# A change to a kernel

A Trainium2 kernel in raw Bass. Each change is traced through the code before it is run; then its result is given, and at the end why.

## The inputs

From the reference program:

~~~python
D_MODEL = 1024
BATCH = 1
SEQ = 512
DEPTH = 2
D_MIX = D_MODEL
W_CONV = D_MIX // 4
W_GLA = D_MIX // 4
W_MLA = D_MIX // 4
W_CFM = D_MIX // 4
SC_WIDTH = 3
GLA_HEADS = 4
GLA_DV = W_GLA // GLA_HEADS
GLA_DK = GLA_DV // 2
GLA_LOWRANK = 16
GLA_TAU = 16.0
GLA_CHUNK = 64
MLA_HEADS = 4
MLA_V_DIM = W_MLA // MLA_HEADS
MLA_NOPE = 64
MLA_ROPE = 32
MLA_Q_RANK = 256
MLA_KV_RANK = 128
ROPE_BASE = 10000.0
Q_BLOCK = 128
CFM_WIDTH = 31
D_FF = 2816
FFN_CONV_WIDTH = 3
DN_ALPHA = (2.0 * DEPTH) ** 0.25
DN_BETA = (8.0 * DEPTH) ** -0.25
EPS = 1e-5
SPLIT_SIZES = (
    W_CONV, W_CONV, W_CONV,
    GLA_HEADS * GLA_DK, GLA_HEADS * GLA_DK, W_GLA, W_GLA,
    GLA_LOWRANK, GLA_LOWRANK,
    MLA_Q_RANK, MLA_KV_RANK, MLA_ROPE,
    2 * W_CFM,
)
D_IN = sum(SPLIT_SIZES)
DEPTH_2 = 1
CTX_LEN = 256
GRID_W = 64
MIX_W = 2 * D_MODEL
SSD_HEADDIM = 64
SSD_W = 3 * MIX_W // 4
SSD_HEADS = SSD_W // SSD_HEADDIM
SSD_GROUPS = 4
SSD_HPG = SSD_HEADS // SSD_GROUPS
SSD_STATE = 128
def setup_inputs(seed=0):
    out = dict(first_inputs(seed))
    for name, value in second_inputs(seed + 1).items():
        if name != "x":
            out[name + "_2"] = value
    return out
def setup_inputs(seed=0):
    import zlib
    import numpy as np
    out = dict(_drawn_inputs(seed))
    spreads = {}
    factors = {'b_gla_a': 8.0,
     'g_gla_head': 6.704,
     'g_mla_q': 6.305,
     'g_mla_kv': 4.272,
     'g_cfm_ln': 5.17,
     'b_cfm_ln': 4.92,
     'g_branch': 3.417,
     'ctx_2': 7.158,
     'c_ctx_2': 8.0,
     'b_mod_2': 2.88,
     'norm1_w_2': 5.312,
     'norm2_w_2': 3.384,
     'conv_b_2': 21.996,
     'd_skip_2': 35.232,
     'ssd_norm_w_2': 6.205,
     'pool_scale_2': 2.799,
     'router_b_2': 6.975,
     'b1_2': 24.877,
     'b2_2': 64.0,
     'final_norm_w_2': 8.148}
    for name, (base, spread) in spreads.items():
        noise = np.random.default_rng([zlib.crc32(name.encode()), seed]).standard_normal(out[name].shape)
        drawn = base * np.exp(spread * noise) if base else spread * noise
        out[name] = jnp.asarray(drawn.astype(out[name].dtype))
    for name, factor in factors.items():
        out[name] = (out[name] * factor).astype(out[name].dtype)
    return out
~~~

## The kernel

This version passes the check below. Parts that the changes do not touch are left out, as marked.

~~~python
from contextlib import ExitStack
import numpy as np
import concourse.bass as bass
from concourse import mybir
P = 128
T = 512
TB = T // P
D = 1024
KD = D // P
DEPTH = 2
D_FF = 2816
KF = D_FF // P
HEADS = 4
DK = 32
DV = 64
NOPE = 64
ROPE = 32
MIX = 256
SUB = 16
NSUB = P // SUB
CFM_TAPS = 31
FFN_TAPS = 3
GLA_TAU = 16.0
GRID_W = 64
GRID_ROWS = T // GRID_W
POOL_WINDOWS = (2, 4, 8, 16)
POOL_PAD = max(POOL_WINDOWS) // 2
CTX = 256
CB = CTX // P
NB = TB + CB
GROUPS = 4
HPG = 6
SSD_HEADS = GROUPS * HPG
HEAD_W = 64
SSD_W = SSD_HEADS * HEAD_W
GW = HPG * HEAD_W
XC = SSD_W // P
SSD_TAPS = 5
DT_W = 2 * SSD_HEADS
EXPERTS = 32
TOP_K = 4
SPLITS = 6
MOE_TILES = 3 * KD
NSPLIT = 3
ACT_SLOTS = 9
ROWS_X = 2 * T
NO_LOGIT = -3e38
# ... lines 48 to 53 stand in the diff
EPS2 = 1e-6
RING = 8
TILE = 1024
TWO_PI = 2.0 * np.pi
WORK = 26016
ROUNDER = float(1.5 * 2 ** 23)
F32 = mybir.dt.float32
F32R = mybir.dt.float32r
I32 = mybir.dt.int32
ALU = mybir.AluOpType
ACT = mybir.ActivationFunctionType
AX = mybir.AxisListType.X
COMMON_COLS = [("ln_in_g", 8), ("ln_in_b", 8)]
LAYER_COLS = [("sc_w", 6), ("gla_b", 2), ("gla_head_g", 2), ("mla_q_g", 2), ("mla_kv_g", 1), ("cfm_w", 62),
              ("cfm_g", 2), ("cfm_b", 2), ("branch_g", 8), ("ln1_g", 8), ("ln1_b", 8),
              ("ffn_w", 3 * 2 * KF), ("ln2_g", 8), ("ln2_b", 8)]
BLOCK2_COLS = [("cond", 16), ("b_mod", 48), ("norm1_w", 8), ("norm2_w", 8), ("final_w", 8),
               ("conv_w", SSD_TAPS * (XC + 2 * GROUPS)), ("conv_b", XC + 2 * GROUPS), ("ssd_norm_w", XC), ("pool_scale", 4)]
ROWS = [("dt_bias", DT_W), ("a_log", DT_W), ("d_skip", SSD_HEADS), ("router_b", EXPERTS)]
CONST_COLS = [("ident", P), ("ones", P), ("ones_d", P), ("ones_mix", P), ("heads64", P), ("upto", P), ("after", P),
              ("inv_freq", 1), ("eps", 1), ("sin_sign", 1), ("eps2", 1), ("before", P), ("from", P), ("pool_share", len(POOL_WINDOWS) * GRID_W)]
def offsets(spec, start=0):
    out, at = {}, start
    for name, n in spec:
        out[name] = (at, n)
        at += n
    return out, at
COMMON_AT, at_ = offsets(COMMON_COLS)
LAYER_AT, LAYER_N = offsets(LAYER_COLS)
BLOCK2_AT, BLOCK2_N = offsets(BLOCK2_COLS, at_ + DEPTH * LAYER_N)
NCOLS = BLOCK2_N
ROW_AT, NROWS = offsets(ROWS)
CONST_AT, NCONST = offsets(CONST_COLS)
PROJ = ["a0", "a1", "gate0", "gate1", "misc", "ckv", "cq0", "cq1", "q", "k",
# ... lines 88 to 93 left out
class Count:
# ... lines 95 to 98 left out
    def up(self, *names):
        self.n += 1
        for name in names:
            self.note(*name)
        return 1
    def all_but(self, last):
        return max(self.n - last, 0)
    def close(self):
        self.found[("per_turn", self.key)] = (self.key, self.n)
def build(nc, io, marks, found):
    with ExitStack() as ctx:
        def sb(name, shape, dt=F32):
            return ctx.enter_context(nc.sbuf_tensor("sb_" + name, shape, dt))
        def sem(name):
            return ctx.enter_context(nc.semaphore(name))
        pe_done, act_done, dve_done = sem("pe_done"), sem("act_done"), sem("dve_done")
        moe_pe_done, moe_act_done, moe_dve_done = sem("moe_pe_done"), sem("moe_act_done"), sem("moe_dve_done")
# ... lines 116 to 125 left out
        s_lo = sem("weight_lo_made")
        s_freed = sem("weight_parts_used")
# ... lines 128 to 136 left out
        s_tile = [sem(f"weight_slot{r}_loaded") for r in range(RING)]
        bank_pairs = [ctx.enter_context(nc.psum_tensor(f"bank{i}", [P, 1024], F32)) for i in range(4)]
        banks = [bank_pairs[i // 2][:, i % 2 * 512:(i % 2 + 1) * 512] for i in range(8)]
# ... lines 140 to 144 left out
        ring = sb("ring", [P, RING, TILE])
# ... lines 146 to 162 left out
        def const(name):
            a, n = CONST_AT[name]
            return consts[:, a:a + n]
        def col(l, name, i=0):
            a = COMMON_AT[name][0] if l is None else at_ + l * LAYER_N + LAYER_AT[name][0]
# ... lines 168 to 243 left out
        probe = sb("probe", [P, 1])
# ... lines 245 to 277 left out
        picks = parts("picks", TB * EXPERTS, 4)[:].rearrange("p (b e) c -> p b e c", e=EXPERTS)
# ... lines 279 to 289 left out
        g_part, sig = region(D // 2), region(D // 2)
        u_part = rows(2, D // 2)
        biases_raw = work[:, raw_at:raw_at + 3 * D]
        idents = region(EXPERTS)
# ... lines 294 to 303 left out
        logits = rows(TB, EXPERTS + TOP_K)
        marked = rows(TB, EXPERTS + TOP_K)
        top8, sought = rows(TB, 8), rows(TB, 8)
        chosen, gate, rank = rows(TB, EXPERTS), rows(TB, EXPERTS), rows(TB, EXPERTS)
        gate_sum = region(TB)
        n_blk, blk_end, above = region(EXPERTS), region(EXPERTS), region(EXPERTS)
        of_block = region(EXPERTS)
# ... lines 311 to 313 left out
        table = rows(4, MAX_BLOCKS + 1).bitcast(I32)
        block = ctx.enter_context(nc.Block())
        def blocks_but_last(eng):
            return eng.value_load(table[0:1, 2, 0:1], min_val=EXPERTS - 1, max_val=MAX_BLOCKS - 1)
        def when(*name):
            return marks[name][1] if marks is not None else 1
        def reached(*name):
            return (sems[marks[name][0]], marks[name][1]) if marks is not None else (pe_done, 1)
        def in_turn(i, *name, more=True, back=0):
            key, count = marks[("moe" if more or back else "moe_last",) + name] if marks is not None else ("pe", 1)
            return i * per_turn(key) + (per_turn(key) * (1 - back) + count)
        def own_turn(i, did):
            return i * per_turn(did.key) + (per_turn(did.key) + did.n)
        def per_turn(key):
            return marks[("per_turn", key)][1] if marks is not None else 64
        def tile_at(n):
            return marks[("tile", n)][1] if marks is not None else n
        def bank_of(*name):
            return banks[marks[("bank",) + name][1] if marks is not None else 0]
        @block.sync
        def _(sp):
            sp.dma_start(consts[:], io["consts"]).then_inc(s_const, 16)
            for i in range(4):
                sp.dma_start(xT[:, 2 * i:2 * i + 2, :],
                             io["x"].rearrange("p (k t) -> p k t", t=T)[:, 2 * i:2 * i + 2, :]).then_inc(s_x[i], 16)
            sp.dma_start(cols[:], io["cols"]).then_inc(s_in, 16)
            sp.dma_start(pos_i[64:128, :], io["positions"].to_broadcast([64, T])).then_inc(s_pos, 16)
            sp.dma_start(rows_sb[:], io["rows"].to_broadcast([P, NROWS])).then_inc(s_pos, 16)
            n_tiles = io["wstream"].shape[0]
            for n in range(n_tiles):
                if n >= RING:
                    sp.wait_ge(s_used, n + 1 - RING)
                sp.dma_start(ring[:, n % RING, :], io["wstream"][tile_at(n)]).then_inc(s_tile[n % RING], 16)
                if n == RING + 1:
                    sp.wait_ge(dve_done, when("zeros"))
                    zeros = padc[:].rearrange("p a t -> p (a t)")[:, 0:D]
                    sp.dma_start(x_rows[T:, :].rearrange("(g p) d -> p g d", p=P),
                                 zeros.unsqueeze(1).to_broadcast([P, ROWS_X // P - TB, D])).then_inc(s_zero, 16)
            def load(e, t, signal, count):
                if t < 2 * KD:
                    src = io["w1"][bass.ds(e * KD + t % KD, 1)].rearrange("a p n -> p (a n)")
                    src = src[:, t // KD * TILE:(t // KD + 1) * TILE]
                else:
                    src = io["w2"][bass.ds(e * KD + t - 2 * KD, 1)].rearrange("a p n -> p (a n)")
                sp.wait_ge(signal, count)
                sp.dma_start(ring[:, t % RING, :], src).then_inc(s_tile[t % RING], 16)
            for t in range(RING):
                load(0, t, s_used, n_tiles + t + 1 - RING)
# ... lines 362 to 379 stand in the diff
            sp.wait_ge(dve_done, when("normed", ("final",), KD - 1))
            sp.dma_start(io["out"].rearrange("p (k t) -> p k t", t=T), xT[:]).then_inc(s_out, 16)
            sp.wait_ge(s_out, 16)
        @block.gpsimd
        def _(pool):
            pool.wait_ge(pe_done, when("full", "proj", 0, "cq1"))
            pool.dma_start(y_rows.rearrange("(g p) d -> p g d", p=P),
                           padc[:].rearrange("p a t -> p (a t)")[:, 0:D].unsqueeze(1).to_broadcast(
                               [P, ROWS_X // P, D])).then_inc(s_put, 16)
            did = Count("pool", found)
            for l in range(DEPTH):
                pool.wait_ge(dve_done, when("query", l, HEADS - 1))
                nc.gpsimd.memset(qdiag, 0.0).then_inc(pool_done, did.up(("qdiag_zero", l)))
            pool.wait_ge(pe_done, when("full", "up", DEPTH - 1, KF - 1, 1))
            pool.dma_start(hc, io["ctx"].rearrange("p (k t) -> p k t", t=CTX)).then_inc(s_ctx, 16)
            pool.wait_ge(act_done, when("norm_out", ("ln2", DEPTH - 1), KD - 1))
            pool.dma_start(residual.rearrange("p (k t) -> p k t", t=T), hT[:]).then_inc(s_res, 16)
            pool.wait_ge(s_res, 16)
            pool.wait_ge(dve_done, when("gated", Z_BESIDE - 1))
            pool.dma_start(hT[:], residual.rearrange("p (k t) -> p k t", t=T)).then_inc(s_res, 16)
            pool.wait_ge(pe_done, when("full", "yt", MIXED_ORDER[-1]))
            pool.dma_start(iota, io["iota"]).then_inc(s_iota, 16)
            for half in range(2):
                for at, name, n in ((0, "b1", 2 * D), (2 * D, "b2", D)):
                    pool.dma_start(biases_raw[half * 32:half * 32 + 32, at:at + n], io[name]).then_inc(s_bias, 16)
            nc.gpsimd.iota(slot_row, pattern=[[P, TB]], base=T, channel_multiplier=1,
                           allow_small_or_imprecise_dtypes=True).then_inc(pool_done, did.up())
            nc.gpsimd.iota(token_row, pattern=[[P, TB]], base=-T, channel_multiplier=1,
                           allow_small_or_imprecise_dtypes=True).then_inc(pool_done, did.up(("token_row",)))
            pool.wait_ge(pool_done, did.n)
            for i in range(P // EXPERTS):
                r = slice(i * EXPERTS, (i + 1) * EXPERTS)
                nc.gpsimd.tensor_copy(idents[r, :], const("ident")[r, r]).then_inc(pool_done, did.up(("idents",)))
# ... lines 413 to 416 left out
            def gather():
                nc.gpsimd.indirect_dma_start(out=block_rows, out_offset=None, in_=x_rows[:, :],
                    in_offset=bass.IndirectOffsetOnAxis(ap=idx_next, axis=0)).then_inc(s_got, 16)
            pool.wait_ge(dve_done, when("table"))
# ... lines 421 to 425 left out
            def pick_slots(turn_did, mark, j, e):
                nc.gpsimd.tensor_copy(slots, iota[:, bass.ds(j * P, P)]).then_inc(mark, turn_did.up())
                nc.gpsimd.tensor_copy(rank_e.unsqueeze(2), rank[:, :, bass.ds(e, 1)]).then_inc(mark, turn_did.up())
                nc.gpsimd.tensor_copy(picks_e[:], picks[:, :, bass.ds(e, 1), :].bitcast(F32).rearrange(
                    "p b e c -> p b (e c)")).then_inc(mark, turn_did.up())
            def block_of(i, ahead):
                e = pool.value_load(table[0:1, 0, bass.ds(i + ahead, 1)], min_val=0, max_val=EXPERTS - 1)
                return e, pool.value_load(table[0:1, 1, bass.ds(i + ahead, 1)], min_val=0, max_val=TB - 1)
# ... lines 434 to 449 left out
            def route(i, more):
                turn_did = Count("pool", found, ("moe" if more else "moe_last",))
# ... lines 452 to 454 left out
                if more:
# ... lines 456 to 458 left out
                    pool.wait_ge(moe_act_done, in_turn(i, "meta_kept", more=more))
                    nc.gpsimd.tensor_tensor(row_next, meta[:, 0:1], slot_row[:, bass.ds(j, 1)],
# ... lines 461 to 465 left out
                    after(turn_did, 2, (moe_pool_done, own_turn(i, turn_did)), (moe_pe_done, in_turn(i, "x_t", 1, back=1)))
# ... lines 467 to 472 left out
                    pool.wait_ge(moe_pe_done, in_turn(i, "y_bias", more=more))
                    nc.gpsimd.tensor_copy(sel, idents[:, bass.ds(e, 1)].to_broadcast([P, P])).then_inc(
                        moe_pool_done, turn_did.up(("sel",)))
                    after(turn_did, 3, (moe_pool_done, own_turn(i, turn_did)), (moe_act_done, in_turn(i, "y_kept", 1,
                        more=more)))
                    nc.gpsimd.indirect_dma_start(out=y_rows[:, :], out_offset=bass.IndirectOffsetOnAxis(ap=idx_cur,
                        axis=0), in_=y_slot, in_offset=None, compute_op=ALU.add).then_inc(s_put, 16)
                    turn_did.close()
            last = blocks_but_last(pool)
            with pool.Fori(0, last) as i:
                route(i, True)
            route(last, False)
        @block.tensor
        def _(pe):
# ... lines 487 to 489 left out
            def bank(*name):
                b = state["job"] % 8
                state["job"] += 1
                if holder[b] is not None:
# ... lines 494 to 504 left out
            def loaded(index):
# ... lines 506 to 508 left out
                pe.wait_ge(s_tile[n % RING], 16 * (n // RING + 1))
                return ring[:, n % RING, :]
# ... lines 511 to 515 left out
            def modulation(c):
                out = bank("mod_rows", c)
                pe.wait_ge(act_done, when("csil"))
                first = state["tile"] % RING
                for j in range(4):
                    loaded(MOD_AT + 4 * c + j)
                whole = min(4, RING - first)
# ... lines 523 to 553 left out
            def norm(tag, src, at, n, ones, center=True, width=T):
                if center and tag[0] == "in":
                    out = bank("mean", tag)
                    for k in range(n):
                        pe.wait_ge(s_x[k // 2], 16)
                        mm(out[:], ones, src[:, k, :], k == 0, k == n - 1, *(("mean", tag) if k == n - 1 else ()))
                if center and tag[0] == "cfm":
                    pe.wait_ge(dve_done, when("norm_in", tag))
                    chunks(("mean", tag), lambda k: ones, lambda k: src[:, k, :], n)
                chunks(("var", tag), lambda k: ones, lambda k: squares(width)[:, at + k, :], n, width=width,
# ... lines 564 to 588 left out
            ident, ones, ones_mix, ones_d = const("ident"), const("ones"), const("ones_mix"), const("ones_d")
            norm(("in",), xT, 0, KD, ones_d)
            for l in range(DEPTH):
# ... lines 592 to 595 left out
                norm(("kv", l), sq, 0, 1, ones, center=False)
# ... lines 597 to 680 left out
                for c in range(2):
                    norm(("gla", l, c), sq, c, 1, const("heads64"), center=False)
# ... lines 683 to 738 left out
                def up(t, c, v):
                    hi, lo = split_tile(t)
                    pe.wait_ge(dve_done, when("w_lo", l, t))
                    out = bank("up", l, c, v)
                    for k in range(KD):
                        three(out, hi, lo, h_hi, h_lo, k, k, k == 0, k == KD - 1,
                              *(("up", l, c, v) if k == KD - 1 else ()))
                    did.note("split_used", l, t)
                    used()
                def down(t, p, m):
# ... lines 749 to 751 left out
                    for c in range(8 * p, min(8 * p + 8, KF)):
                        if m == 0:
                            pe.wait_ge(dve_done, when("act_ff", l, c))
                        last = c in (8 * p + 7, KF - 1)
                        three(out, hi, lo, act_hi_ff, act_lo_ff, c % 8, c % ACT_SLOTS, c == 8 * p, last,
                              *(("down", l, p, m) if last else ()))
# ... lines 758 to 827 left out
            for b in range(NB):
                for d, tri in enumerate((const("upto"), const("from"))):
# ... lines 830 to 832 left out
            mm(bank("total")[:, 0:NB * DT_W], ones, la.rearrange("p b n -> p (b n)"), True, True, "total")
# ... lines 834 to 838 left out
            for s, (d, kind, b) in enumerate(SCAN):
                if kind == "c" and s in POOL_BEFORE:
                    pool_projection(POOL_BEFORE[s])
                if kind == "x":
# ... lines 843 to 850 left out
                    def segments(g):
                        pe.wait_ge(dve_done, when("seg_in", s, g))
                        for half in range(2):
                            mm(bank("seg", s, g, half)[:, 0:GW], const(("after", "before")[d]),
# ... lines 855 to 880 left out
            def bank_in(b, *name):
                if holder[b] is not None:
# ... lines 883 to 907 left out
            def out2_products(half, outs, j, i):
# ... lines 909 to 914 left out
                last = i == MIXED - 1
                mm(outs[j][:], hi, mixed_hi[k], i == 0, False)
                mm(outs[j][:], lo, mixed_hi[k], False, False)
                mm(outs[j][:], hi, mixed_lo[k], False, last,
                   *(("out2", 4 * half + j) if last else ("out2_used", n) if j == 3 else ()))
# ... lines 920 to 950 left out
            columns(("router",), w, lambda k: xT[:, k, :], EXPERTS, T, ("norm_out", ("x2",)))
# ... lines 952 to 958 left out
            for b in range(TB):
                mm(out[:, b * EXPERTS:(b + 1) * EXPERTS], logits_t[:, b * P:(b + 1) * P], idents, True, True,
# ... lines 961 to 970 left out
            for b in range(TB + 1):
                for c in range(min(b + 1, TB)):
                    mm(out[:, b * EXPERTS:(b + 1) * EXPERTS], const("before") if c == b else ones, chosen[:, c, :],
                       c == 0, c == min(b, TB - 1), *(("rank",) if (b, c) == (TB, TB - 1) else ()))
            assert state["stream"] == io["wstream"].shape[0] - PAD_TILES
            for b in range(8):
                if holder[b] is not None:
# ... lines 978 to 1012 left out
            pe.wait_ge(dve_done, when("table"))
# ... lines 1014 to 1016 left out
            def expert_block(i, more):
                turn_did = Count("pe", found, ("moe" if more else "moe_last",))
# ... lines 1019 to 1023 left out
                def product(t, left_hi, left_lo, out, k):
                    pe.wait_ge(s_lo, i * MOE_TILES + (t + 1))
# ... lines 1026 to 1030 left out
                    ins.then_inc(s_freed, 1)
                def act_turned(half):
                    pe.wait_ge(moe_dve_done, in_turn(i, "act", half, more=more))
# ... lines 1034 to 1037 left out
                pe.wait_ge(moe_dve_done, in_turn(i, "xg_kept", 1, back=1))
                pe.wait_ge(moe_pool_done, in_turn(i, "sel", back=1))
# ... lines 1040 to 1042 left out
                if more:
                    pe.wait_ge(moe_pool_done, in_turn(i, "pick", back=1))
# ... lines 1045 to 1050 left out
                pe.wait_ge(moe_act_done, in_turn(i, "y_kept", 1, back=1))
                bias(banks[4:6], 2 * D).then_inc(moe_pe_done, turn_did.up(("y_bias",)))
                pe.wait_ge(moe_dve_done, in_turn(i, "act_lo", 0, more=more))
                for k in range(3):
                    product(2 * KD + k, act_hi, act_lo, banks[4:6], k)
                if more:
                    pe.wait_ge(moe_act_done, in_turn(i, "meta_kept", more=more))
                act_turned(1)
                if more:
# ... lines 1060 to 1062 left out
                if more:
                    x_turned(1).then_inc(moe_pe_done, turn_did.up(("x_t", 1)))
                pe.wait_ge(moe_dve_done, in_turn(i, "act_lo", 1, more=more))
                for k in range(4, KD):
                    product(2 * KD + k, act_hi, act_lo, banks[4:6], k)
                if more:
                    turn_did.close()
            last = blocks_but_last(pe)
            with pe.Fori(0, last) as i:
                expert_block(i, True)
            expert_block(last, False)
            pe.wait_ge(dve_done, when("last_rows"))
            state["job"] = 0
            for m in range(KD):
                out = bank("sums", m)
                if m % 4 == 0:
                    pe.wait_ge(moe_act_done, in_turn(last, "y_kept", m // 4, more=False))
# ... lines 1080 to 1090 left out
        def _(act):
            did = Count("act", found)
            norms = []
            def deviation(tag, eps="eps", width=T, scale=1.0, out=None):
                if out is None:
# ... lines 1096 to 1099 left out
                nc.scalar.activation(probe[0:1, :], const("ones")[0:1, 0:1], ACT.Sqrt).then_inc(act_done, did.up())
                act.wait_ge(pe_done, when("full", "var", tag))
                act.wait_ge(act_done, did.n)
                nc.scalar.activation(out, bank_of("var", tag)[:, 0:width], ACT.Sqrt, bias=const(eps),
                    scale=scale).then_inc(act_done, did.up(("free", "var", tag), ("deviation", tag)))
# ... lines 1105 to 1127 left out
            for l in range(DEPTH):
# ... lines 1129 to 1142 left out
                deviation(("kv", l), scale=1.0 / P)
                deviation(("q", l))
                keep("a1"), keep("gate0", ACT.Sigmoid), keep("gate1", ACT.Sigmoid)
# ... lines 1146 to 1156 left out
                scale = (NOPE + ROPE) ** -0.5
# ... lines 1158 to 1176 left out
                keep("q", scale=DK ** -0.5)
                for i in range(HEADS * TB):
# ... lines 1179 to 1182 left out
                    nc.scalar.activation(score[:, i % 2, :], bank_of("score", l, i)[:], ACT.Copy,
                        scale=scale).then_inc(act_done, did.up(("free", "score", l, i), ("score_kept", l, i)))
# ... lines 1185 to 1192 left out
                    if i == DECAY_STEP + 1:
                        for d in range(2):
                            act.wait_ge(dve_done, when("la_abs", l, d))
                            nc.scalar.activation(e_la[:, d, :], e_la[:, d, :], ACT.Exp, scale=-1.0).then_inc(act_done,
                                did.up())
                        for d in range(2):
                            act.wait_ge(act_done, did.all_but(1))
                            nc.scalar.activation(e_la[:, d, :], e_la[:, d, :], ACT.Ln, bias=const("ones")[:,
# ... lines 1201 to 1207 left out
                for j in range(TB):
                    for d in range(2):
                        act.wait_ge(dve_done, when("kdec_arg", l, j, d))
                        nc.scalar.activation(kdec[:, d], kdec[:, d], ACT.Exp, scale=-1.0).then_inc(act_done,
                            did.up(("kdec_exp", l, j, d)))
                    for d in range(2):
                        if 0 < (TB - 1 - j, j)[d]:
# ... lines 1215 to 1219 left out
                            nc.scalar.activation(khat[:, d, j % 2, :], cpos[:, d, j * P:(j + 1) * P], ACT.Exp,
                                bias=cpos[:, d, a:a + 1], scale=-1.0).then_inc(act_done, did.up())
# ... lines 1222 to 1270 left out
                def round_tile_ff(t):
                    n = when("split", l, t)
                    act.wait_ge(s_tile[n % RING], 16 * (n // RING + 1))
                    act.wait_ge(pe_done, when("split_used", l, t - NSPLIT) if t >= NSPLIT else when("full", "var", ("ln1", l)))
                    nc.scalar.activation(split_hi[t % NSPLIT], ring[:, n % RING, :], ACT.Copy).then_inc(act_done,
# ... lines 1276 to 1387 left out
            nc.scalar.activation(dt[:], dt[:], ACT.Exp, scale=-1.0).then_inc(act_done, did.up())
            act.wait_ge(act_done, did.n)
            nc.scalar.activation(dt[:], dt[:], ACT.Ln, bias=const("ones")[:, 0:1]).then_inc(act_done,
# ... lines 1391 to 1416 left out
            for s, (d, kind, b) in enumerate(SCAN):
                if s in POOL_BEFORE:
                    pool_out(POOL_BEFORE[s])
                if kind == "x":
# ... lines 1421 to 1426 left out
                    for g in range(GROUPS):
                        if g >= 2:
                            act.wait_ge(pe_done, when("full", "yd", s, g - 2))
                        elif SCAN_BEFORE_X[s] is not None:
# ... lines 1431 to 1461 left out
            nc.scalar.activation(rs_tok[:], sumsq[:], ACT.Sqrt, bias=const("eps2"),
                scale=1.0 / SSD_W).then_inc(act_done, did.up(("tok_dev",)))
            def round_out2(n):
                half, i = divmod(n, MIXED)
                k, first = MIXED_ORDER[i], when("out2_tiles", half, i // 8)
                for j in range(4):
                    act.wait_ge(s_tile[(first + j) % RING], 16 * ((first + j) // RING + 1))
                if n >= 3:
                    act.wait_ge(pe_done, when("out2_used", n - 3))
                r = first % RING
                nc.scalar.activation(out2_hi[n % 3].rearrange("p (j m) -> p j m", m=P),
                    ring[:, r:r + 4, k % 8 * P:(k % 8 + 1) * P], ACT.Copy).then_inc(act_done, did.up(("out2_hi", n)))
            def round_mixed(i):
                k = MIXED_ORDER[i]
                name, scale = (("poolw", k - XC), col2("pool_scale", k - XC)) if k >= XC else (("yt", k),
                    col2("ssd_norm_w", k))
                act.wait_ge(pe_done, when("full", *name))
                nc.scalar.activation(mixed_hi[k], bank_of(*name)[:], ACT.Copy, scale=scale).then_inc(act_done,
# ... lines 1480 to 1502 left out
                square_out(k)
            deviation(("x2",), "eps2")
            shifted(("x2",), xT, xT, KD, lambda k: modv[:, 3 * KD + k, 0:1])
            for b in range(TB):
                if b == TB // 2:
                    act.wait_ge(dve_done, when("logits_less_max"))
                    act.wait_ge(act_done, did.n)
                    nc.scalar.activation(gate, gate, ACT.Exp).then_inc(act_done, did.up(("gate_exp",)))
                for half in range(2):
                    act.wait_ge(pe_done, when("full", "h2t", b, half))
                    act.wait_ge(act_done, did.n)
                    nc.scalar.activation(h2[:, b, half * 512:(half + 1) * 512], bank_of("h2t", b, half),
                        ACT.Copy).then_inc(act_done, did.up(("h2_row", b, half), ("free", "h2t", b, half)))
            n_tiles = io["wstream"].shape[0]
            by_slot = lambda b: banks[b].rearrange("p (k s) -> p k s", s=P)
            def round_tile(i, t):
                act.wait_ge(s_tile[t % RING], i * (16 * MOE_TILES // RING) + 16 * (n_tiles // RING + t // RING + 1))
                if t >= SPLITS:
                    act.wait_ge(s_freed, i * MOE_TILES + (t + 1 - SPLITS))
                nc.scalar.activation(w_hi[t % SPLITS], ring[:, t % RING, :], ACT.Copy).then_inc(s_hi, 1)
            act.wait_ge(pe_done, when("full", "h2t", TB - 1, 1))
            act.wait_ge(dve_done, when("normed_all", ("x2",)))
            for t in range(SPLITS):
                act.wait_ge(s_tile[t % RING], 16 * (n_tiles // RING + t // RING + 1))
                nc.scalar.activation(w_hi[t % SPLITS], ring[:, t % RING, :], ACT.Copy).then_inc(s_hi, 1)
            for half in range(2):
                act.wait_ge(pe_done, when("first_x_t", half))
                nc.scalar.activation(xg_hi[:, 4 * half:4 * half + 4, :], by_slot((6, 0)[half]),
                    ACT.Copy).then_inc(act_done, did.up(("first_xg_hi", half)))
            act.wait_ge(pe_done, when("first_meta"))
            nc.scalar.activation(meta, banks[7][:, 0:4], ACT.Copy).then_inc(act_done, did.up(("first_meta_kept",)))
            act.wait_ge(dve_done, when("table"))
            act.wait_ge(pool_done, when("first_route"))
# ... lines 1536 to 1548 stand in the diff
                if more:
                    act.wait_ge(moe_pe_done, in_turn(i, "meta", more=more))
                    nc.scalar.activation(meta, banks[7][:, 0:4], ACT.Copy).then_inc(moe_act_done,
                        turn_did.up(("meta_kept",)))
                for t in range(KD + SPLITS - 1, KD + SPLITS + 2):
                    round_tile(i, t)
                round_act(0)
                for t in range(KD + SPLITS + 2, 2 * KD + SPLITS - 1):
                    round_tile(i, t)
                sigmoid(1)
                for t in range(2 * KD + SPLITS - 1, MOE_TILES):
                    round_tile(i, t)
                round_act(1)
                if more:
                    for half in range(2):
                        act.wait_ge(moe_pe_done, in_turn(i, "x_t", half, more=more))
                        nc.scalar.activation(xg_hi[:, 4 * half:4 * half + 4, :], by_slot((6, 0)[half]),
                            ACT.Copy).then_inc(moe_act_done, turn_did.up(("xg_hi", half)))
                    for t in range(MOE_TILES, MOE_TILES + SPLITS):
                        round_tile(i, t)
                act.wait_ge(s_freed, i * MOE_TILES + MOE_TILES)
                act.wait_ge(moe_pool_done, in_turn(i, "gate_cur", more=more))
                act.wait_ge(s_put, i * 16 + 16)
                for n in range(2):
                    nc.scalar.activation(y_slot[:, n * 512:(n + 1) * 512], banks[4 + n], ACT.Copy,
                        scale=gate_cur).then_inc(moe_act_done, turn_did.up(("y_kept", n)))
                if more:
                    turn_did.close()
            last = blocks_but_last(act)
            with act.Fori(0, last) as i:
                expert_block(i, True)
            expert_block(last, False)
            for k in range(KD):
                act.wait_ge(dve_done, when("summed", k))
# ... lines 1583 to 1586 left out
        def _(dve):
# ... lines 1588 to 1597 left out
            def inverse(tag, width=T, out=None):
                if out is None:
# ... lines 1600 to 1648 left out
            nc.vector.tensor_scalar(ang, ang, const("inv_freq")[both, :], None, ALU.mult).then_inc(dve_done, did.up())
# ... lines 1650 to 1679 left out
            nc.vector.tensor_scalar(sin_t[both, :], sin_t[both, :], const("sin_sign")[both, :], None,
                ALU.mult).then_inc(dve_done, did.up())
            for l in range(DEPTH):
# ... lines 1683 to 1727 left out
                one = const("ones")[:, 0:1]
# ... lines 1729 to 1811 left out
                for j in range(TB):
# ... lines 1813 to 1843 left out
                    for d, mask in enumerate((const("upto"), const("after"))):
# ... lines 1845 to 1891 left out
                def rest_of_tile_ff(t):
                    n = when("split", l, t)
                    dve.wait_ge(act_done, when("w_hi", l, t))
                    nc.vector.tensor_tensor(split_lo[t % NSPLIT], ring[:, n % RING, :], split_hi[t % NSPLIT].bitcast(F32),
# ... lines 1896 to 2028 left out
            for s, (d, kind, b) in enumerate(SCAN):
# ... lines 2030 to 2045 left out
                else:
                    mask = const(("upto", "from")[d])
# ... lines 2048 to 2132 left out
            def pool_window(g):
# ... lines 2134 to 2148 left out
                share = const("pool_share")[:, g * GRID_W:(g + 1) * GRID_W].unsqueeze(1).to_broadcast([P, GRID_ROWS, GRID_W])
# ... lines 2150 to 2163 left out
            def rest_of_out2(n):
                half, i = divmod(n, MIXED)
                k, first = MIXED_ORDER[i], when("out2_tiles", half, i // 8)
                r = first % RING
# ... lines 2168 to 2172 left out
            def rest_of_mixed(i):
                k = MIXED_ORDER[i]
                name, scale = (("poolw", k - XC), col2("pool_scale", k - XC)) if k >= XC else (("yt", k),
                    col2("ssd_norm_w", k))
                dve.wait_ge(act_done, when("mixed_hi", k))
                nc.vector.scalar_tensor_tensor(out=mixed_lo[k], in0=bank_of(*name)[:], scalar=scale,
# ... lines 2179 to 2214 left out
            nc.vector.memset(logits[:, :, EXPERTS:], NO_LOGIT).then_inc(dve_done, did.up())
# ... lines 2216 to 2222 left out
            nc.vector.tensor_tensor(logits[:, :, 0:EXPERTS], bank_of("logits")[:,
                0:TB * EXPERTS].rearrange("p (b e) -> p b e", e=EXPERTS),
                row("router_b").unsqueeze(1).to_broadcast([P, TB, EXPERTS]), ALU.add).then_inc(dve_done,
                did.up(("free", "logits")))
            for b in range(TB):
                dve.wait_ge(dve_done, did.n)
                nc.vector.max(top8[:, b, :], logits[:, b, 0:EXPERTS]).then_inc(dve_done, did.up())
# ... lines 2230 to 2232 left out
                nc.vector.tensor_scalar(gate[:, b, :], logits[:, b, 0:EXPERTS], top8[:, b, 0:1], None,
# ... lines 2234 to 2238 left out
            nc.vector.tensor_scalar(chosen, marked[:, :, 0:EXPERTS], PICKED, None, ALU.is_equal).then_inc(dve_done,
# ... lines 2240 to 2248 left out
            nc.vector.tensor_tensor(gate, gate, gate_sum.unsqueeze(2).to_broadcast([P, TB, EXPERTS]),
# ... lines 2250 to 2253 left out
            nc.vector.scalar_tensor_tensor(out=rank, in0=src[:, 0:TB * EXPERTS].rearrange("p (b e) -> p b e",
                e=EXPERTS), scalar=1.0, in1=chosen, op0=ALU.add, op1=ALU.mult).then_inc(dve_done, did.up())
# ... lines 2256 to 2262 left out
            count = src[:, TB * EXPERTS:(TB + 1) * EXPERTS]
# ... lines 2264 to 2272 left out
            one = const("ones")[:, 0:1]
            dve.wait_ge(pool_done, when("token_row"))
            nc.vector.tensor_tensor_scan(blk_end, one.to_broadcast([P, EXPERTS]), n_blk, float(T), ALU.mult,
# ... lines 2276 to 2287 left out
            nc.vector.tensor_scalar(tab[:, 0:1], tab[:, 0:1], EXPERTS - 1.0, None, ALU.min).then_inc(dve_done, did.up())
            dve.wait_ge(dve_done, did.n)
            nc.vector.tensor_scalar(tab[:, 1:2], tab[:, 1:2], -float(T), TB - 1.0, ALU.add, ALU.min).then_inc(dve_done,
                did.up(("block_table",)))
            nc.vector.tensor_scalar(table_f[r, 2, :], blk_end[r, EXPERTS - 1:EXPERTS].to_broadcast([1,
# ... lines 2293 to 2296 left out
            nc.vector.scalar_tensor_tensor(out=picks[:, :, :, 0], in0=rank, scalar=-1.0,
                in1=token_row.unsqueeze(2).to_broadcast([P, TB, EXPERTS]), op0=ALU.mult, op1=ALU.add).then_inc(dve_done,
# ... lines 2299 to 2301 left out
            nc.vector.tensor_tensor(picks[:, :, :, 2], gate, picks[:, :, :, 1].bitcast(F32), ALU.subtract).then_inc(
                dve_done, did.up())
            dve.wait_ge(dve_done, did.n)
            nc.vector.tensor_copy(picks_e_first, picks[:, :, 0, :].bitcast(F32)).then_inc(dve_done, did.up(("picks_e",)))
            dve.wait_ge(pe_done, when("table_turned"))
            for i in range(2):
                nc.vector.tensor_copy(table_f[r, i, :], banks[5][r, i * P:i * P + MAX_BLOCKS + 1]).then_inc(dve_done, did.up())
            dve.wait_ge(dve_done, did.n)
            for primed, key in ((moe_pe_done, "pe"), (moe_act_done, "act"), (moe_dve_done, "dve"),
                                (moe_pool_done, "pool")):
                nc.vector.memset(above[:, 0:1], 0.0).then_inc(primed, per_turn(key))
                dve.wait_ge(primed, per_turn(key))
            nc.vector.tensor_copy(table[r], table_f[r]).then_inc(dve_done, did.up(("table",)))
            dve.wait_ge(dve_done, did.n)
            by_slot = lambda b: banks[b].rearrange("p (k s) -> p k s", s=P)
            def rest_of_tile(i, t):
                dve.wait_ge(s_hi, i * MOE_TILES + (t + 1))
                nc.vector.tensor_tensor(w_lo[t % SPLITS], ring[:, t % RING, :], w_hi[t % SPLITS].bitcast(F32),
                                        ALU.subtract).then_inc(s_lo, 1)
            def rest_of_first_tile(t):
                dve.wait_ge(s_hi, t + 1)
                nc.vector.tensor_tensor(w_lo[t % SPLITS], ring[:, t % RING, :], w_hi[t % SPLITS].bitcast(F32),
                                        ALU.subtract).then_inc(s_lo, 1)
            for t in range(SPLITS // 2):
                rest_of_first_tile(t)
            for half in range(2):
                c = slice(4 * half, 4 * half + 4)
                dve.wait_ge(act_done, when("first_xg_hi", half))
                nc.vector.tensor_tensor(xg_lo[:, c, :], by_slot((6, 0)[half]), xg_hi[:, c, :].bitcast(F32),
                    ALU.subtract).then_inc(dve_done, did.up(("first_xg_kept",)))
            for t in range(SPLITS // 2, SPLITS):
                rest_of_first_tile(t)
            def expert_block(i, more):
                turn_did = Count("dve", found, ("moe" if more else "moe_last",))
# ... lines 2336 to 2342 stand in the diff
                        ALU.max).then_inc(moe_dve_done, turn_did.up())
                    dve.wait_ge(moe_dve_done, own_turn(i, turn_did))
# ... lines 2345 to 2352 stand in the diff
                    nc.vector.tensor_tensor(act_lo[:, c, :], by_slot(6 + half), act_hi[:, c, :].bitcast(F32),
                        ALU.subtract).then_inc(moe_dve_done, turn_did.up(("act_lo", half)))
                for t in range(SPLITS, KD + SPLITS - 1):
                    rest_of_tile(i, t)
                swiglu(0)
                for t in range(KD + SPLITS - 1, KD + SPLITS + 2):
                    rest_of_tile(i, t)
                rest_of_act(0)
                for t in range(KD + SPLITS + 2, 2 * KD + SPLITS - 1):
                    rest_of_tile(i, t)
                swiglu(1)
                for t in range(2 * KD + SPLITS - 1, 2 * KD + SPLITS + 1):
                    rest_of_tile(i, t)
                rest_of_act(1)
                rest_of_tile(i, 2 * KD + SPLITS + 1)
                if more:
                    for half in range(2):
                        c = slice(4 * half, 4 * half + 4)
                        dve.wait_ge(moe_act_done, in_turn(i, "xg_hi", half, more=more))
                        nc.vector.tensor_tensor(xg_lo[:, c, :], by_slot((6, 0)[half]), xg_hi[:, c, :].bitcast(F32),
                            ALU.subtract).then_inc(moe_dve_done, turn_did.up(("xg_kept", half)))
                    for t in range(MOE_TILES, MOE_TILES + SPLITS):
                        rest_of_tile(i, t)
                    dve.wait_ge(moe_dve_done, own_turn(i, turn_did))
                    turn_did.close()
            last = blocks_but_last(dve)
            with dve.Fori(0, last) as i:
                expert_block(i, True)
            expert_block(last, False)
            dve.wait_ge(moe_pool_done, in_turn(last, "gate_cur", more=False))
            nc.vector.tensor_scalar(last_rows, iota, row_next, None, ALU.is_equal).then_inc(dve_done,
                did.up(("last_rows",)))
            for m in range(KD):
# ... lines 2386 to 2390 left out
MIXED = XC + 4
# ... lines 2392 to 2421 left out
def _parts():
    out, left = [], TWO_PI
    for bits in (10, 11, 24):
        e = np.floor(np.log2(left))
        unit = 2.0 ** (e + 1 - bits)
        part = np.floor(left / unit) * unit if bits < 24 else float(np.float32(left))
        out.append(float(part))
# ... lines 2429 to 2433 left out
def _cols(a):
    return np.ascontiguousarray(a.reshape(-1, P).T)
# ... lines 2436 to 2438 left out
def _tiles(w):
    k, m = w.shape[0] // P, w.shape[1] // P
    full = -(-k // 8) * 8
    out = np.zeros((m, full // 8, P, 8, P), w.dtype)
# ... lines 2443 to 2446 left out
def layer_tiles(inp, l):
    w = inp["w_in"][l]
    zeros = lambda n: np.zeros((D, n), w.dtype)
# ... lines 2450 to 2455 left out
    cut["misc"] = np.concatenate([cut["ga"], zeros(32), kr, kr[:, 16:], kr[:, :16]], 1)
# ... lines 2457 to 2462 left out
    uq = np.concatenate([uq, uq[..., 80:96], uq[..., 64:80]], 3).transpose(1, 0, 2, 3).reshape(1, P, TILE)
    ukv = inp["w_mla_ukv"][l].reshape(P, HEADS, 2, 64).transpose(0, 2, 1, 3).reshape(P, 512)
    up = np.zeros((P, 512), w.dtype)
    up[0:16, 0:128] = inp["w_gla_a_up"][l, 0]
    up[16:32, 128:256] = inp["w_gla_a_up"][l, 1]
    out += [uq, np.concatenate([ukv, up], 1)[None], _tiles(inp["w_out"][l])]
    ff = _tiles(inp["w_ffn_up"][l])
    out.append(np.stack([ff[:KF], ff[KF:]], 1).reshape(2 * KF, P, TILE))
    out.append(_tiles(inp["w_ffn_down"][l]))
    return out
def constants():
    f = np.float32
    t = np.arange(P)
    out = {"ident": np.eye(P), "ones": np.ones((P, P)), "ones_d": np.full((P, P), 1 / D),
           "ones_mix": np.full((P, P), 1 / MIX),
           "heads64": (t[:, None] // 64 == t[None] // 64) / 64, "upto": t[:, None] <= t[None],
           "after": t[:, None] > t[None], "eps2": np.full((P, 1), EPS2), "before": t[:, None] < t[None],
           "from": t[:, None] >= t[None], "eps": np.full((P, 1), EPS)}
    inv = f(10000.0) ** (-np.arange(0, ROPE, 2, dtype=f) / f(ROPE))
    out["inv_freq"] = inv[t % 16][:, None]
    out["sin_sign"] = np.where(t % 32 < 16, -1.0, 1.0)[:, None]
    share = []
    for w in POOL_WINDOWS:
        s = np.arange(GRID_W)
        share.append(f(1) / (np.clip(s + w - w // 2, 0, GRID_W) - np.clip(s - w // 2, 0, GRID_W)).astype(f))
    out["pool_share"] = np.tile(np.concatenate(share), (P, 1))
    return np.concatenate([out[n].astype(f) for n, _ in CONST_COLS], 1)
def block2_tiles(inp):
    w = inp["w_in_2"][0]
    xbc, dtw, z, pool = w[:, :2560], w[:, 2560:2608], w[:, 2608:4144], w[:, 4144:]
    dtw = np.concatenate([dtw, np.zeros((D, P - DT_W), w.dtype)], 1)
    z = z.reshape(4, 2, P, 3, 512).transpose(3, 0, 2, 1, 4).reshape(12, P, TILE)
    pw = np.concatenate([inp["pool_w_2"][0].transpose(1, 0, 2).reshape(P, 512), np.zeros((P, 512), w.dtype)], 1)
    router = np.concatenate([inp["router_w_2"][0], np.zeros((D, P - EXPERTS), w.dtype)], 1)
    return [_tiles(inp["w_mod_2"][0]), _tiles(dtw), _tiles(xbc), z, _tiles(pool), pw[None], _tiles(inp["w_out_2"][0]), _tiles(router)]
def layout(inputs):
    inp = {k: np.asarray(v) for k, v in inputs.items()}
# ... lines 2500 to 2506 left out
    cond = np.stack([inp["c_2"][0], inp["c_ctx_2"]], 1).reshape(KD, P, 2).transpose(1, 0, 2).reshape(P, 16)
# ... lines 2508 to 2512 left out
    tiles.append(np.zeros((-n % RING, P, TILE), np.float32))
    return {"x": np.ascontiguousarray(inp["x"][0].T.reshape(KD, P, T).transpose(1, 0, 2).reshape(P, KD * T)),
            "positions": inp["positions"], "cols": np.concatenate(cols, 1), "consts": constants(),
            "wstream": np.concatenate(tiles, 0), "iota": np.tile(np.arange(T, dtype=np.float32), (P, 1)),
            "w1": inp["w1_2"].reshape(EXPERTS * KD, P, 2 * D), "w2": inp["w2_2"].reshape(EXPERTS * KD, P, D),
            "b1": inp["b1_2"].reshape(EXPERTS, 2 * D), "b2": inp["b2_2"].reshape(EXPERTS, D),
            "rows": np.concatenate([r.reshape(1, -1) for r in rows], 1),
            "ctx": np.ascontiguousarray(inp["ctx_2"][0].T.reshape(KD, P, CTX).transpose(1, 0, 2).reshape(P, KD * CTX))}
def kernel(**inputs):
# ... lines 2522 to 2535 left out
    return np.ascontiguousarray(out.reshape(P, KD, T).transpose(2, 1, 0).reshape(1, T, D))
~~~

## The check

Each version is built for the chip and then run in the instruction-level simulator with its race detector on. The run must end, and the outputs must be finite and agree with the reference within bounds. A version can fail by a data race, a semaphore race, a deadlock, NaN or inf, wrong values, a read of memory that it has not written, or a refusal by the build. The simulator fills memory that was never written with NaN and refuses most reads of bytes that still belong to an earlier tile.

## Change 1, to the kernel above

~~~diff
--- before.py
+++ after.py
@@ -48,6 +48,7 @@
 PICKED = 3e38
 SWIGLU_ALPHA = 1.702
 SWIGLU_LIMIT = 7.0
+SIGMOID_LIMIT = float(1.0 / (1.0 + np.exp(-SWIGLU_ALPHA * SWIGLU_LIMIT)))
 MAX_BLOCKS = T * TOP_K // P + EXPERTS
 ALPHA = (2.0 * DEPTH) ** 0.25
 EPS = 1e-5
@@ -362,18 +363,14 @@
             for b in range(TB):
                 sp.wait_ge(act_done, when("h2_row", b, 1))
             sp.dma_start(x_rows[0:T, :].rearrange("(b p) d -> p b d", p=P), h2[:]).then_inc(s_rows, 16)
+            for t in range(RING, MOE_TILES):
+                load(0, t, s_lo, t + 1 - RING)
             sp.wait_ge(dve_done, when("table"))
-            def loads(i, e_next):
-                e = sp.value_load(table[0:1, 0, bass.ds(i, 1)], min_val=0, max_val=EXPERTS - 1)
-                for t in range(RING, MOE_TILES):
-                    load(e, t, s_lo, i * MOE_TILES + (t + 1 - RING))
-                if e_next is not None:
-                    for t in range(RING):
-                        load(e_next, t, s_lo, i * MOE_TILES + (MOE_TILES + t + 1 - RING))
             last = blocks_but_last(sp)
             with sp.Fori(0, last) as i:
-                loads(i, sp.value_load(table[0:1, 0, bass.ds(i + 1, 1)], min_val=0, max_val=EXPERTS - 1))
-            loads(last, None)
+                e = sp.value_load(table[0:1, 0, bass.ds(i + 1, 1)], min_val=0, max_val=EXPERTS - 1)
+                for t in range(MOE_TILES):
+                    load(e, t, s_lo, i * MOE_TILES + (MOE_TILES + t + 1 - RING))
             sp.wait_ge(s_put, last * 16 + 16)
             for b in range(TB):
                 sp.dma_start(h2[:, b, :], y_rows[b * P:(b + 1) * P, :]).then_inc(s_sum, 16)
@@ -1536,13 +1533,16 @@
             def expert_block(i, more):
                 turn_did = Count("act", found, ("moe" if more else "moe_last",))
                 def sigmoid(half):
-                    act.wait_ge(moe_dve_done, in_turn(i, "g_part", half, more=more))
-                    nc.scalar.activation(sig, g_part, ACT.Sigmoid, scale=SWIGLU_ALPHA).then_inc(moe_act_done,
-                        turn_did.up(("sig", half)))
+                    act.wait_ge(moe_dve_done, in_turn(i, "act", 1, back=1) if half == 0 else in_turn(i, "act", 0, more=more))
+                    act.wait_ge(s_freed, i * MOE_TILES + (half + 1) * KD)
+                    nc.scalar.activation(sig, bank_pairs[half][:].rearrange("p (n two) -> p n two", two=2)[:, :, 0],
+                        ACT.Sigmoid, scale=SWIGLU_ALPHA).then_inc(moe_act_done, turn_did.up(("sig", half)))
                 def round_act(half):
                     act.wait_ge(moe_pe_done, in_turn(i, "act_t", half, more=more))
                     nc.scalar.activation(act_hi[:, 4 * half:4 * half + 4, :], by_slot(6 + half),
                         ACT.Copy).then_inc(moe_act_done, turn_did.up(("act_hi", half)))
+                nc.scalar.activation(probe[0:1, :], const("ones")[0:1, 0:1], ACT.Sigmoid).then_inc(moe_act_done,
+                    turn_did.up())
                 for t in range(SPLITS, KD + SPLITS - 1):
                     round_tile(i, t)
                 sigmoid(0)
@@ -2336,7 +2336,7 @@
                 def swiglu(half):
                     pairs = bank_pairs[half][:].rearrange("p (n two) -> p n two", two=2)
                     u = u_part[:, half, :]
-                    dve.wait_ge(s_freed, i * MOE_TILES + (half + 1) * KD)
+                    dve.wait_ge(moe_act_done, in_turn(i, "sig", half, more=more))
                     nc.vector.tensor_scalar(g_part, pairs[:, :, 0], SWIGLU_LIMIT, None, ALU.min).then_inc(moe_dve_done,
                         turn_did.up(("g_part", half)))
                     nc.vector.tensor_scalar(u, pairs[:, :, 1], SWIGLU_LIMIT, -SWIGLU_LIMIT, ALU.min,
@@ -2345,8 +2345,8 @@
                     nc.vector.scalar_tensor_tensor(out=u, in0=u, scalar=1.0, in1=g_part, op0=ALU.add,
                         op1=ALU.mult).then_inc(moe_dve_done, turn_did.up())
                     dve.wait_ge(moe_dve_done, own_turn(i, turn_did))
-                    dve.wait_ge(moe_act_done, in_turn(i, "sig", half, more=more))
-                    nc.vector.tensor_tensor(u, u, sig, ALU.mult).then_inc(moe_dve_done, turn_did.up(("act", half)))
+                    nc.vector.scalar_tensor_tensor(out=u, in0=sig, scalar=SIGMOID_LIMIT, in1=u, op0=ALU.min,
+                        op1=ALU.mult).then_inc(moe_dve_done, turn_did.up(("act", half)))
                 def rest_of_act(half):
                     c = slice(4 * half, 4 * half + 4)
                     dve.wait_ge(moe_act_done, in_turn(i, "act_hi", half, more=more))
~~~

### Trace

1. The diff, hunk by hunk.
   - (a) New host constant `SIGMOID_LIMIT`.
   - (b) The sync queue loads tiles 8..23 of block 0 with expert 0 before its wait for `table`. The `Fori` then loads all 24 tiles of block i+1, and `loads(last, None)` is gone. It touches `ring`, `s_lo`, `s_tile` and `table`.
   - (c) ACT `sigmoid(half)` reads the even columns of `bank_pairs[half]` instead of `g_part`, with waits on `moe_dve_done` and `s_freed`. A one-element Sigmoid into `probe` opens each turn and counts on `moe_act_done`.
   - (d) DVE `swiglu` replaces its `s_freed` wait by a wait for `sig`.
   - (e) The later `sig` wait and the multiply become one `scalar_tensor_tensor` with a min.

2. Hunk (b), which expert. Is block 0 always expert 0? The untouched line `load(0, t, s_used, ...)` already fills tiles 0..7 of block 0 from expert 0. `blocks_but_last` has `min_val=EXPERTS - 1`, so there are at least 32 blocks for 32 experts, and block 0 belongs to expert 0. For t = 16..23, `io["w2"][bass.ds(t - 16, 1)]` has rows 0..7, inside expert 0's eight.

3. Hunk (b), counts. Before the loop, t = 8 waits for `s_lo` 1 and t = 23 for 16. In the loop at i = 0, t = 0 waits for 17, t = 8 for 25 and t = 23 for 40. The old code gave 17 for the same next tile 0 and, at i = 1, t = 8, `24 + 1` = 25. At i = last-1, t = 23 the count is (last-1)*24 + 40 = last*24 + 16, equal to the old `loads(last, None)`. Each DMA writes slot t % 8 after the low part of the slot's previous tile was made. That DVE op waited for `s_hi`, so both readers of the slot are done, and the slot's earlier load had reached its full 16. Two DMAs never share one `s_tile` in flight.

4. Hunk (b), hang. Can sync stall on `s_lo` 16 while something needs sync? The low part of tile 15 is made inside block 0, after `table`. Block 0 needs from sync the `x_rows` DMA, queued ahead, and, to reach `s_lo` 16, tiles 8..15, which need `s_lo` 1..8. Tiles 0..5 come from `rest_of_first_tile`, and tiles 6 and 7 already sit in the ring. Nothing between the new loads and the `table` wait serves another engine. The `value_load` of `table` still comes after the wait, so the read is ordered.

5. Hunk (c), the wait on the previous turn. `in_turn(i, "act", 1, back=1)` picks the `("moe", "act", 1)` mark and gives i*per_turn + count. At i = 0 the primed `moe_dve_done` equals per_turn, at least count, so it passes. At i = 5 it is 5*per_turn + count, exactly what `own_turn` gives for turn 4. In the last block, turn last-1 ran with more=True and the key matches. So `sig` is rewritten for half 0 only after DVE's last read of it. For half 1, `act` 0 of this turn guards it in the same way.

6. First write of `sig` in block 0. Could older tenants of the bytes still be live, now that the wait for `g_part` is gone? `s_freed` >= 8 needs PE's tile 7, which waits for `s_lo` 8, a DVE increment after `table` and after the router work. ACT also waited for `first_route` on the pool. Setup work on both engines is ordered ahead. Closed on the printed lines.

7. PSUM reads. `product` for tiles 0..7 completes at `s_freed` i*24+8 and for 8..15 at i*24+16, the same counts DVE used. ACT reads [P, 512] fp32 with stride 2 over two banks. The Trainium skill's advanced-details page states that one instruction may read several PSUM banks, and ACT may read PSUM. `sig` is D//2 = 512 wide, so shapes agree. The PSUM page warns that even ACT and DVE reads of one bank collide. Here DVE's first read of the pair comes after `moe_act_done` reaches `sig`, and ACT next reads banks 6, 2 and 3. While DVE reads banks 0 and 1, ACT is in `round_tile` and `round_act(0)`, bank 6. For half 1, DVE reads banks 2 and 3 while ACT works on SBUF and bank 7.

8. PE overwriting the banks. `x_turned(1)` writes bank 0 after `act_turned(1)`, which waits for `act` 1. The next turn's writes follow that too. DVE's `act` follows its wait for `sig`, so ACT's read is ordered transitively. The bank arguments of the up products are left out; the `s_freed` counts fix when the pair is complete.

9. Hang check in a turn. ACT rounds tiles 6..12, tile 12 needing `s_freed` 7, then `sigmoid(0)` needs 8. PE tile 7 needs `s_lo` 8; DVE makes the low parts of 6..12 before `swiglu(0)`. So 8 arrives, then `sig`, then DVE proceeds. Before `sigmoid(1)` ACT has rounded through tile 20, and DVE makes low parts through 20 before `swiglu(1)`. PE reaches tile 15, giving `s_freed` 16. `act` 0 was already made, since `round_act(0)` needed its transpose. No cycle.

10. The probe. Is its increment early against the priming of `moe_act_done`? DVE primes, waits per_turn, and only then signals `table`, which ACT awaited. `Count` raises per_turn and every mark by one, in both the "moe" and "moe_last" forms. Is the repeated write to `probe` ordered on ACT? DVE's wait for `sig` 0 includes the probe's increment, and ACT's `sigmoid(1)` waits for the `act` 0 that follows. So the next turn's write is ordered. Earlier `probe` writes in `deviation` were followed by `act.wait_ge(act_done, did.n)`.

11. Hunk (d), waits lost with `s_freed`. `u_part` was read by PE transposes of the previous turn. PE issued tile 7 of this turn later, and ACT's `s_freed` wait passes that on through `sig`. `g_part` now has DVE readers only; the `own_turn` wait after the product closes its reuse.

12. Hunk (e), values. Reference factor: sigmoid(1.702*min(g, 7)). Sigmoid is increasing, so this is min(sigmoid(1.702 g), sigmoid(11.914)), about 0.9999933. The instruction computes (sig min limit) * u, with u = (u+1)*min(g,7) already completed by the `own_turn` wait. In-place output is elementwise with matching addresses. Large positive g saturates at 1 and is cut; very negative g was unclamped before as well. No inf arises.

13. Weighing. The riskiest new access is ACT's read of `bank_pairs[half]` beside DVE's read. It closes on `dve.wait_ge(moe_act_done, in_turn(i, "sig", half, more=more))`. The rewrite of `sig` closes on the `act` waits, and the load counts match the old sequence. The forecast is a pass, with small doubt from omitted PE lines.

Verdict before the run: it passes the check (chance of passing: 90 in 100).

### Result

The version passed the check.

## Why change 1 passed

A near version failed with a data race:

~~~text
PsumBankConflict: PSUM bank conflict (core 0): Activation READ(bank0) and the earlier DVE READ(bank0) both use PSUM bank 0, partitions 0-31, and nothing orders them: the earlier instruction is DVE instruction #1838 and engine Activation is only synchronized with DVE instructions through #1831.
Prior Instruction I-17972 : DVE TensorScalarPtr out=[dt.float32@sb_work_set+19600:[[26016, 128], [1, 512]]] in=[dt.float32@bank0_set+1:[[1024, 128], [2, 512]], 7, -7] op0=AluOpType.min reverse0=False op1=AluOpType.max reverse1=False apply_transpose=False is_tensor_scalar_addr=False is_scalar_tensor_tensor=False is_tensor_tensor_scan=False negate_second_output=False  update:S[moe_dve_done]++1
[cut]
~~~

From that version to this one:

~~~diff
--- before.py
+++ after.py
@@ -2337,5 +2337,5 @@
                     pairs = bank_pairs[half][:].rearrange("p (n two) -> p n two", two=2)
                     u = u_part[:, half, :]
-                    dve.wait_ge(s_freed, i * MOE_TILES + (half + 1) * KD)
+                    dve.wait_ge(moe_act_done, in_turn(i, "sig", half, more=more))
                     nc.vector.tensor_scalar(g_part, pairs[:, :, 0], SWIGLU_LIMIT, None, ALU.min).then_inc(moe_dve_done,
                         turn_did.up(("g_part", half)))
@@ -2346,5 +2346,4 @@
                         op1=ALU.mult).then_inc(moe_dve_done, turn_did.up())
                     dve.wait_ge(moe_dve_done, own_turn(i, turn_did))
-                    dve.wait_ge(moe_act_done, in_turn(i, "sig", half, more=more))
                     nc.vector.scalar_tensor_tensor(out=u, in0=sig, scalar=SIGMOID_LIMIT, in1=u, op0=ALU.min,
                         op1=ALU.mult).then_inc(moe_dve_done, turn_did.up(("act", half)))
~~~

The place most likely to break was the new ACT read of `bank_pairs[half]`. Before the change DVE alone read those two banks in `swiglu`, and ACT's Sigmoid read `g_part` in SBUF. Now both engines read the same banks, and without a wait between them both could start on the same `s_freed` count.

The rule comes from the Trainium skill's PSUM page, and the message applies it: two engines on one bank and quadrant collide, reads against reads included.

The line that keeps it right is `dve.wait_ge(moe_act_done, in_turn(i, "sig", half, more=more))`, which now stands before DVE's first read of the pair. DVE touches the banks only after ACT's Sigmoid has completed.

The near version kept `dve.wait_ge(s_freed, i * MOE_TILES + (half + 1) * KD)` there and waited for `sig` only before the last multiply. Its message names DVE instruction #1838, the clamp to 7 and -7 on bank 0, against an Activation read of bank 0. Activation was synchronized with DVE only through #1831, so nothing ordered the two reads.

In the other direction, ACT's next Sigmoid reads follow its wait for `in_turn(i, "act", 1, back=1)`. Its `xg_hi` read of bank 0 comes earlier, in the same turn, and follows PE's `x_t` 1, which follows `act_turned(1)`. PE's next writes of the pair follow DVE's reads through the `act` waits.

The trace in hindsight. The forecast was right. Step 7 decided it: it named the read-read bank rule and the DVE wait for `sig`, the very line the near version lacks there. Step 13 ranks that access as the riskiest.

One step has a slip. Step 7 says "for half 1, DVE reads banks 2 and 3 while ACT works on SBUF and bank 7". `round_act(1)` reads `by_slot(6 + half)`, which is bank 7, but only after `act` 1, when DVE has finished with banks 2 and 3. Beside DVE's half 1 reads ACT runs only `round_tile`. Step 7 makes the same slip for half 0: `round_act(0)` waits for `act_t` 0, which follows `act` 0, so its read of bank 6 does not run beside DVE's reads of banks 0 and 1. Its list "ACT next reads banks 6, 2 and 3" also leaves out the copy of `banks[7][:, 0:4]` into `meta`, which comes right after `sigmoid(0)` when `more` is true. That read can run beside DVE's reads, but bank 7 is a different bank, so the conclusion stands.

The counts recomputed in step 3 (17, 25, 40, last*24 + 16) hold. Step 8 rests on left-out PE lines for the bank writes. The pass settles that doubt for the simulator only; a chip was not run.

To carry over. When an operand moves from SBUF to a PSUM bank that another engine also reads, check that a wait stands before the first access of whichever engine comes second, since two reads of one bank and quadrant also collide.
